# A change to a kernel

A Trainium2 kernel in raw Bass. Each change is traced through the code before it is run; then its result is given, and at the end why.

## The inputs

From the reference program:

~~~python
D_MODEL = 1024
BATCH = 1
SEQ = 512
DEPTH = 1
D_MIX = D_MODEL
D_REC = D_MIX // 2
D_ATT = D_MIX - D_REC
N_LRU_BLOCKS = 8
LRU_BLOCK = D_REC // N_LRU_BLOCKS
LRU_C = 8.0
CONV_WIDTH = 4
HEAD_DIM = 64
N_HEADS = D_ATT // HEAD_DIM
DILATED_PATTERNS = ((128, 1), (512, 4), (2048, 16))
ROPE_THETA = 10000.0
NORM_EPS = 1e-6
NEG_INF = -1e30
D_IN_PROJ = 2 * D_REC + 4 * D_ATT
SPLIT_IDX = (D_REC, 2 * D_REC, 2 * D_REC + D_ATT, 2 * D_REC + 2 * D_ATT, 2 * D_REC + 3 * D_ATT)
DEPTH_2 = 2
GRID_W = 64
CTX_LEN = 256
Q_BLOCK = 128
EPS = 1e-6
N_MOD = 6
A_HEADS = D_MODEL // 256
A_VDIM = 2 * HEAD_DIM
B_HEADS = D_MODEL // 128
B_KV_HEADS = B_HEADS // 4
B_GROUP = B_HEADS // B_KV_HEADS
A_Q = A_HEADS * 2 * HEAD_DIM
A_K = A_HEADS * 2 * HEAD_DIM
A_V = A_HEADS * A_VDIM
B_Q = B_HEADS * HEAD_DIM
B_K = B_KV_HEADS * HEAD_DIM
B_V = B_KV_HEADS * HEAD_DIM
EVEN_SPLITS = [A_Q, A_Q + A_K, A_Q + A_K + A_V, A_Q + A_K + A_V + B_Q, A_Q + A_K + A_V + B_Q + B_K]
MLA_NOPE = 64
def setup_inputs(seed=0):
    out = dict(first_inputs(seed))
    for name, value in second_inputs(seed + 1).items():
        if name != "x":
            out[name + "_2"] = value
    return out
def setup_inputs(seed=0):
    import zlib
    import numpy as np
    out = dict(_drawn_inputs(seed))
    spreads = {}
    factors = {'conv_b': 4.05,
     'b_rg_a': 8.0,
     'b_rg_x': 8.0,
     'b_ada_2': 4.578,
     'norm_mix_2': 3.808,
     'a_qk_norm_2': 6.244,
     'diff_lambda_2': 4.528,
     'a_subln_2': 2.972,
     'b_qk_norm_2': 8.0,
     'mla_q_norm_2': 8.0,
     'mla_kv_norm_2': 5.1,
     'mla_qk_norm_2': 8.0}
    for name, (base, spread) in spreads.items():
        noise = np.random.default_rng([zlib.crc32(name.encode()), seed]).standard_normal(out[name].shape)
        drawn = base * np.exp(spread * noise) if base else spread * noise
        out[name] = __import__('jax').numpy.asarray(drawn.astype(out[name].dtype))
    for name, factor in factors.items():
        out[name] = (out[name] * factor).astype(out[name].dtype)
    return out
~~~

## The kernel

This version passes the check below. Parts that the changes do not touch are left out, as marked.

~~~python
from contextlib import ExitStack
import numpy as np
import concourse.bass as bass
from concourse import mybir
ALU = mybir.AluOpType
ACT = mybir.ActivationFunctionType
F32 = mybir.dt.float32
FR = mybir.dt.float32r
I32 = mybir.dt.int32
U32 = mybir.dt.uint32
AX = mybir.AxisListType.X
D = 1024
# ... lines 13 to 35 left out
def constants():
    ident = np.eye(128, dtype=np.float32)
# ... lines 38 to 47 left out
    def grid(dim):
# ... lines 49 to 51 left out
        row, col = (t // 64).astype(np.float32), (t % 64).astype(np.float32)
# ... lines 53 to 59 left out
class Counts:
    def __init__(self, nc, ctx, known):
        self.nc, self.ctx, self.known = nc, ctx, known
        self.sems, self.n, self.found, self.bank = {}, {}, {}, {}
# ... lines 64 to 67 left out
    def up(self, name, *key, by=1):
        n = self.n[name] = self.n.get(name, 0) + by
        self.found[(name, *key)] = n
        return self.sem(name), by
# ... lines 72 to 77 left out
class Engine:
    def __init__(self, name, engine, counts):
        self.name, self.e, self.c, self.seen = name, engine, counts, {}
    def up(self, name, *key, by=1):
        return self.c.up(name, *key, by=by)
    def read(self, *label):
        return self.c.sem(f"read{self.c.bank[label][0]}"), 1
    def bank_of(self, label):
        return self.c.bank[label][0]
    def wait_ge(self, name, *key):
        if name == "read":
            b, v = self.c.bank[key]
            name = f"read{b}"
        elif name == "full":
            name = f"full{self.c.bank[key][0]}"
            v = self.c.value(name, key)
        else:
            v = self.c.value(name, key)
        if self.seen.get(name, 0) < v:
            self.e.wait_ge(self.c.sem(name), v)
            self.seen[name] = v
class Banks:
    def __init__(self, engine, counts):
        self.e, self.c, self.n = engine, counts, {}
    def fill(self, b, *label):
        n = self.n.get(b, 0)
        if n and self.e.seen.get(f"read{b}", 0) < n:
            self.e.e.wait_ge(self.c.sem(f"read{b}"), n)
            self.e.seen[f"read{b}"] = n
        self.n[b] = n + 1
        self.c.bank[label] = (b, n + 1)
        return b
    def full(self, *label):
        return self.e.up(f"full{self.c.bank[label][0]}", *label)
def program(nc, T, out, known):
    ctx = ExitStack()
    with ctx:
        C = Counts(nc, ctx, known)
        v, s, g, pe, sp = nc.vector, nc.scalar, nc.gpsimd, nc.tensor, nc.sync
        V, S, G, P, Q = (Engine("V", v, C), Engine("S", s, C), Engine("G", g, C), Engine("P", pe, C),
                         Engine("Q", sp, C))
        K = Banks(P, C)
        arena = nc.sbuf_tensor("AR", [128, 207 * 256], F32)
        AR = arena.__enter__()
        arena.__exit__(None, None, None)
        RWX = [ctx.enter_context(nc.sbuf_tensor("RW3", [128, 4096], FR))]
        ctx.enter_context(nc.sbuf_tensor("gap0", [128, 71 * 256], F32))
        RX = ctx.enter_context(nc.sbuf_tensor("RX", [128, 3200], FR))
        RA = ctx.enter_context(nc.sbuf_tensor("RA", [128, 1664], FR))
        ctx.enter_context(nc.sbuf_tensor("gap1", [128, 40 * 256 - 4864], F32))
        RW = [ctx.enter_context(nc.sbuf_tensor(f"RW{i}", [128, 4096], FR)) for i in range(3)] + RWX
        PS = ctx.enter_context(nc.psum_tensor("PS", [128, 8, 512], F32))
        psf = PS[:].rearrange("p b n -> p (b n)")
        def bank(b):
            return PS[:, b, :]
        class Region:
            def __init__(self, kb, size):
                self.at, self.end = int(kb * 256), int((kb + size) * 256)
# ... lines 136 to 143 left out
        GB = [AR[:, (24 + 4 * i) * 256:(28 + 4 * i) * 256] for i in range(4)]
        MS = Region(40, 4)
        RB0, RB1 = (AR[:, (44 + 4 * i) * 256:(48 + 4 * i) * 256] for i in range(2))
        M = Region(52, 11)
        XN0, H0, F0 = 63 * 256, 87 * 256, 111 * 256
        SLOT = [AR[:, (175 + 16 * i) * 256:(191 + 16 * i) * 256] for i in range(2)]
        SLOT += [AR[:, (111 + 16 * i) * 256:(127 + 16 * i) * 256] for i in range(4)] + [AR[:, 16 * 256:32 * 256]]
        XN6 = AR[:, XN0:XN0 + 24 * 256].rearrange("p (j d) -> p j d", j=6)
# ... lines 152 to 163 left out
        ident, sel, mask, inv = M.take(128), M.take(384), M.take(512), M.take(32)
# ... lines 165 to 174 left out
        MC = {j: M.take(16).rearrange("p (k m) -> p k m", m=2) for j in (0, 1, 3, 4)}
        MG = {1: M.take(16).rearrange("p (k m) -> p k m", m=2), 4: M.take(16).rearrange("p (k m) -> p k m", m=2)}
# ... lines 177 to 245 left out
        def slot_freed(e, slot, key):
# ... lines 247 to 255 left out
            elif kind == "oute":
                e.wait_ge("full", "oute", key[1], 5)
            elif kind == "outo":
                e.wait_ge("full", "outo", key[1], 3)
# ... lines 260 to 266 stand in the diff
                e.wait_ge("used1", key)
        RS, SSQ = {}, {}
        def rstd_mem(tag, n, tmp=None):
            tmp = st(3 * n) if tmp is None else tmp
# ... lines 271 to 303 left out
                e.wait_ge("full", "adab", l, j, ada_groups(l, j)[-1][0], 1)
# ... lines 305 to 317 left out
        def pe_ada_mm(l, j, h, b, k0=0, k1=8):
# ... lines 319 to 400 left out
        NORM = {"n1": (X, XN6, 4, 0, -1, (0, 1)), "nc": (CX, XN6[:, 4:6, :], 2, 4, 0, (0, 1)),
# ... lines 402 to 438 left out
        def pe_hT(tag, behind=None):
# ... lines 440 to 458 left out
        def dve_hT(tag):
            sh, sc = MC[NORM[tag][5][0]], MG[NORM[tag][5][1]]
# ... lines 461 to 470 left out
        def act_hT(tag):
            sh, sc = MC[NORM[tag][5][0]], MG[NORM[tag][5][1]]
            mod_wait(S, tag)
            n = 0
            for c in range(8):
                for pi, (j0, nj, m_) in enumerate(HTP[tag]):
                    n += 1
                    if n % 2 == 0:
                        S.wait_ge("full", "hT", tag, c, pi)
                        s.activation(hT_of(tag)[:, c, 128 * j0:128 * (j0 + nj)],
                                     bank(S.bank_of(("hT", tag, c, pi)))[:, 0:128 * nj], ACT.Identity,
                                     bias=sh[:, c, m_:m_ + 1], scale=sc[:, c, m_:m_ + 1])\
# ... lines 483 to 490 stand in the diff
                rest, self.fill = list(fill), []
                for i in range(n):
# ... lines 493 to 498 stand in the diff
                        uses = qp_use[r_]
                        u["cell"] = QP[r_][len(uses) % 2]
                        u["cell_before"] = uses[-2] if len(uses) >= 2 else None
                        uses.append((tag, i))
        def pool_attn(A):
            for i, u in enumerate(A.units):
                r_ = u["row"]
                if u["cell_before"]:
                    G.wait_ge("full", "sc", *u["cell_before"])
# ... lines 508 to 543 stand in the diff
                    nn = u["nk"] // 128
                    b = K.fill(6 + (i // 2 if A.mixed else i) % 2, "pv", A.tag, i)
                    P.wait_ge("read", "tr", A.tag, i)
                    u["vready"](P)
                    ptc = A.Pt[i % len(A.Pt)]
                    for k in range(nn):
                        m = pe.matmul(bank(b)[:, 0:128], ptc[:, 128 * k:128 * k + 128], u["v"](k), start=(k == 0),
                                      stop=(k == nn - 1))
                    m.then_inc(*K.full("pv", A.tag, i))
                i = step - 4
# ... lines 554 to 556 left out
        def act_exp(A, i):
            u = A.units[i]
            nk, p0 = u["nk"], 2 * (i % 2)
            pc = A.Pb[i % len(A.Pb)]
            if i >= 4:
                if A.units[i - 4].get("skip"):
                    S.wait_ge("mix2", A.tag, i - 3)
# ... lines 564 to 570 stand in the diff
            ex.then_inc(*(S.up("exp", A.tag, i) if A.masked else S.read("sc", A.tag, i)))
        def act_attn(A, fill=None):
            n = len(A.units)
            for step in range(n + 4):
                i = step - 1
                if A.mixed and 0 <= i < n and A.units[i].get("mix"):
                    pc = A.Pb[i % len(A.Pb)]
                    S.wait_ge("mixr", A.tag, i)
                    S.wait_ge("read", "sc", A.tag, i)
                    s.activation(pc[:, 0:A.units[i]["nk"]], pc[:, 0:A.units[i]["nk"]], ACT.Copy,
                                 scale=A.rd[:, i % 8:i % 8 + 1]).then_inc(*S.up("mixs", A.tag, i))
                if step < n:
                    act_exp(A, step)
                i = step - 2
                if 0 <= i < n and i % 2 == 0 and not A.units[i].get("skip"):
                    nk = A.units[i]["nk"]
                    if i >= len(A.Pt):
                        S.wait_ge("full", "pv", A.tag, i - len(A.Pt))
                    S.wait_ge("full", "tr", A.tag, i)
                    s.copy(A.Pt[i % len(A.Pt)][:, 0:nk], psf[:, 2048:2048 + nk]).then_inc(*S.read("tr", A.tag, i))
                i = step - 4
                if 0 <= i < n:
                    for it in A.fill[i]:
                        fill(it)
        def dve_max(A, i):
            u = A.units[i]
            nk, p0 = u["nk"], 2 * (i % 2)
            nm = A.mx[:, i % 8:i % 8 + 1]
            sc_ = psf[:, 512 * p0:512 * p0 + nk]
            V.wait_ge("full", "sc", A.tag, i)
            if i >= 8:
                V.wait_ge("exp", A.tag, i - 8) if A.masked else V.wait_ge("read", "sc", A.tag, i - 8)
            if A.masked:
                if i >= 4:
                    V.wait_ge("full", "tr", A.tag, i - 4)
                v.tensor_tensor_reduce(out=A.Pb[i % len(A.Pb)][:, 0:nk], in0=sc_, in1=mask[:, u["moff"]:u["moff"] + nk],
                                       scale=1.0, scalar=-3e38, op0=ALU.add, op1=ALU.max, accum_out=nm)\
                    .then_inc(*V.read("sc", A.tag, i))
                V.wait_ge("read", "sc", A.tag, i)
                v.tensor_scalar(nm, nm, -1.0, None, ALU.mult).then_inc(*V.up("mx", A.tag, i))
            else:
                v.tensor_reduce(nm, sc_, AX, ALU.max, negate=True).then_inc(*V.up("mx", A.tag, i))
        def dve_mid(A, i):
            rd = A.rd[:, i % 8:i % 8 + 1]
# ... lines 615 to 620 left out
        def dve_attn(A, fill=None):
            n = len(A.units)
            for step in range(n + 4):
# ... lines 624 to 629 left out
                if odd:
                    nk = A.units[i]["nk"]
                    pc, p_ = A.Pb[i % len(A.Pb)], A.Pb[(i - 1) % len(A.Pb)]
# ... lines 633 to 638 left out
                if 0 <= i < n and i % 2 and not A.units[i].get("skip"):
                    nk = A.units[i]["nk"]
                    k = i - (len(A.Pt) if not A.mixed else 2 * len(A.Pt))
                    if not A.mixed and i >= len(A.Pt):
                        V.wait_ge("full", "pv", A.tag, i - len(A.Pt))
                    if A.mixed and i >= 2:
                        V.wait_ge("full", "pv", A.tag, i - 2)
                    V.wait_ge("full", "tr", A.tag, i)
                    v.tensor_copy(A.Pt[i % len(A.Pt)][:, 0:nk], psf[:, 2048:2048 + nk])\
                        .then_inc(*V.read("tr", A.tag, i))
                i = step - 3
                if 0 <= i < n and not A.units[i].get("skip"):
                    u = A.units[i]
                    b, vo, dv = V.bank_of(("pv", A.tag, i)), u.get("vo", 0), u["dv"]
                    V.wait_ge("full", "pv", A.tag, i)
                    if A.mixed:
                        v.tensor_copy(u["out"], bank(b)[:, vo:vo + dv]).then_inc(*V.read("pv", A.tag, i))
                    else:
                        V.wait_ge("rd", A.tag, i)
                        v.tensor_scalar(u["out"], bank(b)[:, vo:vo + dv], A.rd[:, i % 8:i % 8 + 1], None, ALU.mult)\
                            .then_inc(*V.read("pv", A.tag, i))
                i = step - 4
# ... lines 661 to 680 stand in the diff
                for j in range(nts):
                    b = K.fill(n % 4, key, h, j)
                    n += 1
                    for c in range(8):
                        m = pe.matmul(bank(b), OT[:, c, 128 * j:128 * j + 128], w[:, c, :], start=(c == 0),
# ... lines 686 to 692 stand in the diff
                    dst = OT[:, c, 128 * j0:128 * (j0 + nj)]
                    if scale_blk is not None and c < 4:
                        s.activation(dst, src, ACT.Copy, scale=scale_blk).then_inc(*S.read("ot", key, k))
                    else:
# ... lines 697 to 703 stand in the diff
                    dst = OT[:, c, 128 * j0:128 * (j0 + nj)]
                    if scale_blk is not None and c < 4:
                        v.tensor_scalar(dst, src, scale_blk, None, ALU.mult).then_inc(*V.read("ot", key, k))
                    else:
                        v.tensor_copy(dst, src).then_inc(*V.read("ot", key, k))
# ... lines 709 to 711 left out
            for h in range(2):
                for j in range(nts):
                    gi = GB[1] if j < 4 else GB[2]
# ... lines 715 to 720 left out
        def pool_outproj(key, tmps):
            n = 0
            for h in range(2):
                for j in range(OUTP[key]):
                    dst = XALL[:, j, 512 * h:512 * h + 512]
                    G.wait_ge("read", key, h, j)
# ... lines 727 to 1075 left out
        units = []
# ... lines 1077 to 1085 left out
        fills = [("lru", i) for i in range(5)] + fine(-1, 2) + [("silu_gb", j) for j in range(4)]
# ... lines 1087 to 1220 left out
                v.scalar_tensor_tensor(mixb[:, j, :], mixb[:, j, :], RS["mix"][1][:, j:j + 1], GB[0], ALU.mult,
                                       ALU.mult).then_inc(*V.up("x1", j, 0))
# ... lines 1223 to 1225 left out
        QK = AR[:, F0:F0 + 14 * 768].rearrange("p (b t) -> p b t", b=14)
        VV = AR[:, F0 + 10752:F0 + 14592].rearrange("p (j n) -> p j n", j=6)
# ... lines 1228 to 1255 left out
        def dve_swap_mul(dst, src, tab, nh, q_, name, *key):
            dv = dst.rearrange("p (h r e f) -> p h r e f", h=nh, r=2, e=2)
# ... lines 1258 to 1268 left out
        behind = [(1, 4), (1, 5)]
# ... lines 1270 to 1338 left out
        def dve_even():
            for kind, *ij in EVEN:
                if kind == "hT":
                    dve_hT("ne")
                elif kind == "hn":
# ... lines 1344 to 1347 left out
                    r_ = RS[("h", i, j)][1]
# ... lines 1349 to 1369 left out
                    else:
                        t = v.tensor_tensor(heads(U_), heads(A_),
                                            gq4[:, tset, :].unsqueeze(1).broadcast_to([128, nh, 64]), ALU.mult)
# ... lines 1373 to 1378 left out
        def QK_ready(e):
            e.wait_ge("read", "hturn", *HTS[-1])
            e.wait_ge("read", "hturn", *HTS[-2])
        def VV_ready(e):
            e.wait_ge("vvb", 5)
# ... lines 1384 to 1389 stand in the diff
            for h in range(4):
                for c in range(2):
                    units.append(dict(q=QK[64 * c:64 * c + 64, h, 128 * j:128 * j + 128], k=QK[:, 4 + h, k0:k0 + nk],
                                      row=c, nk=nk, dv=128, ready=QK_ready, vready=VV_ready,
                                      v=lambda k, h=h, k0=k0: VV[:, k0 // 128 + k, 128 * h:128 * h + 128],
                                      out=O6[:, j, 128 * h:128 * h + 128], skip=(c == 0), mix=(c == 1)))
        ATA = Attn("ea", units, Pb4, PTb)
        units = []
        for j in range(6):
            k0, nk = (0, 768) if j < 4 else (512, 256)
            for h in range(8):
# ... lines 1401 to 1410 stand in the diff
        sq = AR[:, H0 + 4608:H0 + 5120]
        def pe_fillB(it):
            pass
        def act_fillB(it):
            if it[0] == "sq":
                j = it[1]
                S.wait_ge("read", "pv", "ea", 45)
                S.wait_ge("read", "pv", "ea", 47)
                if j:
                    S.wait_ge("sub", j - 1)
                s.activation(sq, O6[:, j, 0:512], ACT.Square).then_inc(*S.up("subsq", j))
            if it[0] == "rstd":
                act_rstd("sub")
        def dve_fillB(it):
# ... lines 1425 to 1433 left out
            if it[0] == "mul":
                j = it[1]
                o3 = O6[:, j, 0:512].rearrange("p (h f) -> p h f", f=128)
                V.wait_ge("rs", "sub")
                v.tensor_tensor(o3, o3, RS["sub"][1][:, 4 * j:4 * j + 4].unsqueeze(2).broadcast_to([128, 4, 128]),
# ... lines 1439 to 1449 stand in the diff
        MLAST = {0: "oute", 1: "outo"}
        XDRAM = {0: T["x_rows"], 1: out.rearrange("a t d -> (a t) d")}
# ... lines 1452 to 1455 left out
        PIECE_AT = {l: {p: i for i, p in enumerate(PIECES[l])} for l in range(2)}
        lt, tk = AR[0:16, H0 + 768:H0 + 1536], AR[0:48, H0:H0 + 512]
        vals, idxu = AR[0:48, H0 + 512:H0 + 576], AR[0:48, H0 + 576:H0 + 640].bitcast(U32)
        idxf = AR[0:48, H0 + 640:H0 + 704]
        def dims(l):
            return (6, 96, 96) if l == 0 else (4, 64, 128)
        def moe_mem(l):
            R = dims(l)[1]
# ... lines 1464 to 1475 left out
        def raw_half(key, hf):
            w = weight(key)
            nk = w.shape[1] // 2
# ... lines 1479 to 1494 left out
        def pe_topk(l):
            nts = dims(l)[0]
# ... lines 1497 to 1523 left out
        def dve_topk(l):
            nts = dims(l)[0]
# ... lines 1526 to 1566 left out
        def act_aff(l):
            nts = dims(l)[0]
# ... lines 1569 to 1618 left out
        def pe_experts(l):
            nts, R, Mc = dims(l)
            xs, yo, ac, xF, aF, XT = moe_mem(l)
            nb_ = 0
            def use(key, outs, op):
                for hf in range(2):
                    i = PIECE_AT[l][(key, hf)]
                    k0 = 4 * key[3] + 2 * hf
# ... lines 1627 to 1719 left out
        def dve_experts(l):
            nts, R, Mc = dims(l)
# ... lines 1722 to 1774 left out
        def pe_experts1():
            xs = moe_mem(1)[0]
            nb_ = 0
            for kind, e, h in moe_order():
# ... lines 1779 to 1792 left out
                else:
# ... lines 1794 to 1802 left out
                    for c in range(4):
                        op = aF1[e % 2][:, c, 64 * h:64 * h + 64] if kind == "down" else xF1[e % 2][:, 4 * h + c, :]
                        for q_ in range(2):
                            m = pe.matmul(bank(b)[64 * q_:64 * q_ + 64, :], op, w[:, c, 512 * q_:512 * q_ + 512],
                                          start=(h == 0 and c == 0), stop=(h == 1 and c == 3),
                                          tile_position=(0, 64 * q_))
# ... lines 1809 to 1857 left out
        def pool_experts(l):
            nts, R, Mc = dims(l)
            xs, yo, ac, xF, aF, XT = moe_mem(l)
            def gather(e):
# ... lines 1862 to 1865 left out
                g.indirect_dma_start(xs[e % 3], None, T["h_rows"],
                                     bass.IndirectOffsetOnAxis(ap=IDX[0:R, e:e + 1], axis=0))\
                    .then_inc(*G.up(f"gath{e % 3}", l, e, by=16))
            def scatter(e):
                if l == 0:
                    G.wait_ge("read", "down", l, e, 0)
                    G.wait_ge("read", "down", l, e, 1)
                else:
                    G.wait_ge("read", "down1", e)
                G.wait_ge("xw", l)
                if e:
                    G.wait_ge("scat", l, e - 1)
                g.indirect_dma_start(XDRAM[l], bass.IndirectOffsetOnAxis(ap=IDX[0:R, e:e + 1], axis=0), yo[e % 2], None,
                                     compute_op=ALU.add).then_inc(*G.up("scat", l, e, by=16))
            G.wait_ge("read", MLAST[l], 1, OUTP[MLAST[l]] - 1)
# ... lines 1881 to 1886 left out
        def act_moe(l):
            tag = f"m{l}"
            if l:
                S.wait_ge("full", "route", 0, 0)
# ... lines 1891 to 1897 stand in the diff
            s.preload_act_table_set("exp_and_others")
            act_experts1() if l else act_experts(l)
        def dve_moe(l):
            tag = f"m{l}"
            res_wait(V, MLAST[l])
# ... lines 1903 to 1922 left out
        def sp_moe(l):
            nts = dims(l)[0]
# ... lines 1925 to 2004 left out
        def dve_odd():
# ... lines 2006 to 2035 left out
            for i, (j0, nj) in enumerate(((0, 4), (4, 2))):
                V.wait_ge("full", "ck", i)
                v.tensor_scalar(ckT[:, 128 * j0:128 * (j0 + nj)], bank(6 + i)[:, 0:128 * nj], col("mla_kv_norm_2"), None,
                                ALU.mult).then_inc(*V.read("ck", i))
        STM = [(AR[:, o_:o_ + 512], AR[:, p_:p_ + 384], AR[:, p_ + 384:p_ + 512], AR[:, p_ + 512:p_ + 544])
               for o_, p_ in ((XN0 + 4096, XN0 + 4608), (H0 + 4608, H0 + 5120), (F0 + 15808, XN0 + 5152))]
        UP = [(j, False) for j in range(6)] + [(j, True) for j in range(4)]
        def up_free(e, gi, k):
            n = 10 * gi + k - 3
            if n >= 0:
                e.wait_ge("full", "ut", n // 10, n % 10)
            else:
                e.wait_ge("full", "ck", 1)
# ... lines 2049 to 2055 stand in the diff
                b = K.fill(6, "ut", gi, k)
                P.wait_ge("upU", gi, k)
                if not UP[k][1]:
                    P.wait_ge("upk", gi, k)
                U_ = STM[(10 * gi + k) % 3][1]
                for h in range(4):
                    m = pe.transpose(bank(b)[0:96, 128 * h:128 * h + 128], U_[:, 96 * h:96 * h + 96], ident)
                m.then_inc(*K.full("ut", gi, k))
            if i < 10:
                j, isq = UP[i]
                b = K.fill(7, "up", gi, i)
                if isq:
                    weight_wait(P, ("qup",))
                    w = weight(("qup",))
                    for c in range(2):
                        P.wait_ge("read", "cq", c)
                    for c in range(2):
                        m = pe.matmul(bank(b)[:, 0:384], cqT[:, c, 128 * j:128 * j + 128],
                                      w[:, c, 384 * gi:384 * gi + 384], start=(c == 0), stop=(c == 1))
                else:
                    weight_wait(P, ("kvup",))
                    w = weight(("kvup",))
                    for c in range(2):
                        P.wait_ge("read", "ck", c)
                    m = pe.matmul(bank(b), ckT[:, 128 * j:128 * j + 128], w[:, 0, 512 * gi:512 * gi + 512], start=True,
                                  stop=True)
                m.then_inc(*K.full("up", gi, i))
        def act_up(gi, i):
            if 0 <= i - 3 < 10:
                k = i - 3
                j, isq = UP[k]
                grp_free(S, gi)
                S.wait_ge("full", "ut", gi, k)
                s.copy(GRP[gi % 2][0 if isq else 1][:, :, 128 * j:128 * j + 128],
                       bank(6)[0:96, :].rearrange("p (h t) -> p h t", h=4)).then_inc(*S.read("ut", gi, k))
            if i < 10:
                j, isq = UP[i]
                A_, U_, W_, q_ = STM[(10 * gi + i) % 3]
                up_free(S, gi, i)
                S.wait_ge("full", "up", gi, i)
                if isq:
                    s.copy(A_[:, 0:384], bank(7)[:, 0:384]).then_inc(*S.up("upA", gi, i))
                    s.activation(U_, bank(7)[:, 0:384], ACT.Square).then_inc(*S.read("up", gi, i))
                else:
                    s.copy(A_, bank(7)).then_inc(*S.up("upA", gi, i))
                    s.activation(U_[:, 0:256].rearrange("p (h f) -> p h f", h=4),
                                 bank(7).rearrange("p (h f) -> p h f", h=4)[:, :, 0:64], ACT.Square)\
                        .then_inc(*S.read("up", gi, i))
            if 0 <= i - 1 < 10:
                k = i - 1
                n_ = 8 if UP[k][1] else 4
                q_ = STM[(10 * gi + k) % 3][3]
                S.wait_ge("upa", gi, k)
                s.activation(q_[:, 8 + n_:8 + 2 * n_], q_[:, 8:8 + n_], ACT.Ln).then_inc(*S.up("upy"))
                S.wait_ge("upy")
                s.activation(q_[:, 8 + n_:8 + 2 * n_], q_[:, 8 + n_:8 + 2 * n_], ACT.Exp, scale=-0.5)\
                    .then_inc(*S.up("upy", gi, k))
        def dve_up(gi, i):
# ... lines 2114 to 2168 left out
        def pool_up(gi, i):
            k = i - 1
            if 0 <= k < 10 and not UP[k][1]:
                j = UP[k][0]
                A_, U_, W_, q_ = STM[(10 * gi + k) % 3]
                grp_free(G, gi)
                G.wait_ge("read", "up", gi, k)
                g.tensor_copy(GRP[gi % 2][2][:, j, :].rearrange("p (h f) -> p h f", h=4),
                              A_.rearrange("p (h f) -> p h f", h=4)[:, :, 64:128]).then_inc(*G.up("upv", gi, j))
                G.wait_ge("kr", 5)
# ... lines 2179 to 2201 stand in the diff
            pe_bcols()
            pe_ada(-1, 0, 7)
            pe_ada(-1, 1, 6)
# ... lines 2205 to 2209 left out
            pe_attn(AT1, pe_fill1)
            pe_ybT()
            pe_wout()
# ... lines 2213 to 2219 stand in the diff
            pe_ada(1, 2, 7)
            pe_hT("no")
# ... lines 2222 to 2232 stand in the diff
            dve_bcols()
            dve_ada(-1, 0)
            dve_ada(-1, 1)
# ... lines 2236 to 2245 left out
            dve_attn(AT1, dve_fill1)
# ... lines 2247 to 2252 left out
            dve_tables()
            dve_even()
            V.wait_ge("full", "even", 4, 5)
# ... lines 2256 to 2262 stand in the diff
            dve_moe(0)
            dve_ada(1, 1)
            V.wait_ge("xr", 0)
            dve_norm("no")
            dve_ada(1, 2)
            dve_hT("no")
            dve_tables_odd()
# ... lines 2270 to 2279 stand in the diff
            act_loads()
            s.preload_act_table_set("natural_log_exp_and_others")
            act_silu()
# ... lines 2283 to 2292 left out
            act_attn(AT1, act_fill1)
# ... lines 2294 to 2297 left out
            act_rstd("mix")
            s.preload_act_table_set("natural_log_exp_and_others")
            act_grid()
            S.wait_ge("x1", 3)
            act_norm("ne")
            act_even()
# ... lines 2304 to 2310 stand in the diff
            s.preload_act_table_set("natural_log_exp_and_others")
            S.wait_ge("xr", 0)
            act_norm("no")
            act_hT("no")
            act_gmt()
# ... lines 2316 to 2325 stand in the diff
            g.memset(WAX, 0.0).then_inc(*G.up("wax0", 0))
            g.memset(sl, 0.0).then_inc(*G.up("slz"))
            g.memset(sl2, 0.0).then_inc(*G.up("slz", 0))
# ... lines 2329 to 2340 stand in the diff
            for i, (key, src) in enumerate(LOADS):
                slot, no, (k, n) = LOAD_AT[key]
                if i == 1:
                    sp_loads()
                    Q.wait_ge("d0", "x")
# ... lines 2346 to 2351 left out
                if key == ("ada", 1, 2, 1):
                    Q.wait_ge("scat", 0, 15)
                    sp.dma_start(XALL, T["x_rows"].rearrange("(j p) d -> p j d", p=128))\
                        .then_inc(*Q.up("xr", 0, by=16))
                if slot == 2 and key[0:2] in (("ada", 0), ("ada", 1)) or key[0:2] in (("gate", 0), ("up", 0)):
                    Q.wait_ge("full", "oute", 1, 5)
# ... lines 2358 to 2364 stand in the diff
                sp.dma_start(dst if len(src.shape) == 2 else dst.rearrange("p (c n) -> p c n", c=k), src).then_inc(*Q.up(f"w{slot}", key, by=16))
            Q.wait_ge("scat", 1, 15)
        tensor()
# ... lines 2368 to 2398 left out
~~~

## The check

Each version is built for the chip and then run in the instruction-level simulator with its race detector on. The run must end, and the outputs must be finite and agree with the reference within bounds. A version can fail by a data race, a semaphore race, a deadlock, NaN or inf, wrong values, a read of memory that it has not written, or a refusal by the build. The simulator fills memory that was never written with NaN and refuses most reads of bytes that still belong to an earlier tile. The race detector takes semaphore waits and drains, with what follows from them, as order. Queue order serves between TensorE's matmuls and transposes, except in the row-tile case below; on another engine it does not order a compute instruction's write after an earlier compute instruction's read, whatever the distance. It also counts as data races, when nothing orders them, two engines on one PSUM bank and 32-partition quadrant, reads included; two matmuls from different row tiles of one tiling mode into one bank and quadrant; and two Pool instructions in which different Q7 cores both read or both write the same 16 partitions, the cores being counted from each operand's start partition. A wait on an engine's compute instruction covers its earlier compute instructions. Most reads of SBUF or PSUM bytes last written under another tensor's name are refused, padding included.

## Change 1, to the kernel above

~~~diff
--- before.py
+++ after.py
@@ -260,7 +260,7 @@
             elif kind == "odd":
                 e.wait_ge("full", "odd", 5)
             elif kind in ("qup", "kvup"):
-                e.wait_ge("full", "pv", "o3", 15)
+                e.wait_ge("full", "up", 3, 9)
             elif key[1] == 0:
                 e.wait_ge("split", key, 1)
             else:
@@ -483,8 +483,9 @@
                             .then_inc(*S.read("hT", tag, c, pi))
         qp_use = [[], []]
         class Attn:
-            def __init__(self, tag, units, Pb, Pt, masked=False, fill=()):
+            def __init__(self, tag, units, Pb, Pt, masked=False, fill=(), fills=None, Rb=None):
                 self.tag, self.units, self.Pb, self.Pt, self.masked = tag, units, Pb, Pt, masked
+                self.Rb = Rb
                 self.mx, self.den, self.rd = st(16), st(8), st(8)
                 self.mixed = bool(units[-1].get("mix"))
                 n = len(units)
@@ -493,6 +494,8 @@
                     k = -(-len(rest) // (n - i))
                     self.fill.append(rest[:k])
                     rest = rest[k:]
+                if fills is not None:
+                    self.fill = [fills.get(i, []) for i in range(n)]
                 for i, u in enumerate(units):
                     r_ = u.get("row")
                     if r_ is not None:
@@ -508,36 +511,43 @@
                 u["ready"](G)
                 G.wait_ge("qz", 0)
                 g.tensor_copy(u["cell"][64 * r_:64 * r_ + 64, :], u["q"]).then_inc(*G.up("qp", A.tag, i))
+        def pe_scores(A, i):
+            u = A.units[i]
+            p0, nk = 2 * (i % 2), u["nk"]
+            K.fill(p0, "sc", A.tag, i)
+            if nk > 512:
+                K.fill(p0 + 1, "sc2", A.tag, i)
+                K.n[p0 + 1] -= 1
+            u["ready"](P)
+            if u.get("row") is not None:
+                P.wait_ge("qp", A.tag, i)
+            q = u["cell"] if u.get("row") is not None else u["q"]
+            for a in range(0, nk, 512):
+                e_ = min(nk, a + 512)
+                m = pe.matmul(PS[:, p0 + a // 512, 0:e_ - a], q, u["k"][:, a:e_], start=True, stop=True)
+            m.then_inc(*K.full("sc", A.tag, i))
+        def pe_turn_p(A, i, behind=None):
+            pc = A.Pb[i % len(A.Pb)]
+            K.fill(4, "tr", A.tag, i)
+            if A.units[i].get("mix"):
+                P.wait_ge("mix2", A.tag, i)
+            else:
+                P.wait_ge("exp", A.tag, i) if A.masked else P.wait_ge("read", "sc", A.tag, i)
+            for k in range(A.units[i]["nk"] // 128):
+                m = pe.transpose(PS[:, 4 + k // 4, 128 * (k % 4):128 * (k % 4) + 128],
+                                 pc[:, 128 * k:128 * k + 128], ident)
+            if behind is not None:
+                k = A.units[i]["nk"] // 128
+                m = pe.transpose(PS[:, 4 + k // 4, 128 * (k % 4):128 * (k % 4) + 128], behind, ident)
+            m.then_inc(*K.full("tr", A.tag, i))
         def pe_attn(A, fill=None):
             n = len(A.units)
             for step in range(n + 4):
                 if step < n:
-                    i, u = step, A.units[step]
-                    p0, nk = 2 * (i % 2), u["nk"]
-                    K.fill(p0, "sc", A.tag, i)
-                    if nk > 512:
-                        K.fill(p0 + 1, "sc2", A.tag, i)
-                        K.n[p0 + 1] -= 1
-                    u["ready"](P)
-                    if u.get("row") is not None:
-                        P.wait_ge("qp", A.tag, i)
-                    q = u["cell"] if u.get("row") is not None else u["q"]
-                    for a in range(0, nk, 512):
-                        e_ = min(nk, a + 512)
-                        m = pe.matmul(PS[:, p0 + a // 512, 0:e_ - a], q, u["k"][:, a:e_], start=True, stop=True)
-                    m.then_inc(*K.full("sc", A.tag, i))
+                    pe_scores(A, step)
                 i = step - 2
                 if 0 <= i < n and not A.units[i].get("skip"):
-                    pc = A.Pb[i % len(A.Pb)]
-                    K.fill(4, "tr", A.tag, i)
-                    if A.units[i].get("mix"):
-                        P.wait_ge("mix2", A.tag, i)
-                    else:
-                        P.wait_ge("exp", A.tag, i) if A.masked else P.wait_ge("read", "sc", A.tag, i)
-                    for k in range(A.units[i]["nk"] // 128):
-                        m = pe.transpose(PS[:, 4 + k // 4, 128 * (k % 4):128 * (k % 4) + 128],
-                                         pc[:, 128 * k:128 * k + 128], ident)
-                    m.then_inc(*K.full("tr", A.tag, i))
+                    pe_turn_p(A, i)
                 i = step - 3
                 if 0 <= i < n and not A.units[i].get("skip"):
                     u = A.units[i]
@@ -564,7 +574,7 @@
                 else:
                     S.wait_ge("full", "tr", A.tag, i - 4)
             if i >= 8:
-                S.wait_ge("rd", A.tag, i - 8)
+                S.wait_ge("rd", A.tag, i - 8 + (i % 2 == 0 and A.Rb is not None))
             S.wait_ge("mx", A.tag, i)
             ex = s.activation(pc[:, 0:nk], pc[:, 0:nk] if A.masked else psf[:, 512 * p0:512 * p0 + nk], ACT.Exp,
                               bias=A.mx[:, i % 8:i % 8 + 1], accum_out=A.den[:, i % 8:i % 8 + 1])
@@ -661,20 +671,126 @@
                 if 0 <= i < n:
                     for it in A.fill[i]:
                         fill(it)
+        def pool_pairs(A, fill=None):
+            n = len(A.units)
+            for step in range(n + 4):
+                if step < n and A.units[step].get("row") is not None:
+                    u = A.units[step]
+                    r_ = u["row"]
+                    if u["cell_before"]:
+                        G.wait_ge("full", "sc", *u["cell_before"])
+                    u["ready"](G)
+                    G.wait_ge("qz", 0)
+                    if step >= 4 and step % 2 == 0:
+                        G.wait_ge("rb", A.tag, step - 3)
+                    g.tensor_copy(u["cell"][64 * r_:64 * r_ + 64, :], u["q"]).then_inc(*G.up("qp", A.tag, step))
+                i = step - 2
+                if i % 2 and 0 <= i < n:
+                    if A.units[i].get("row") is not None:
+                        G.wait_ge("qp", A.tag, min(step, n - 1))
+                    G.wait_ge("rd", A.tag, i)
+                    if i >= 4:
+                        G.wait_ge("full", "tr", A.tag, i - 4)
+                    g.tensor_copy(A.Rb[i // 2 % 2].rearrange("p (r f) -> p r f", r=2),
+                                  A.rd[:, (i - 1) % 8:(i - 1) % 8 + 2].unsqueeze(2).broadcast_to([128, 2, 64]))\
+                        .then_inc(*G.up("rb", A.tag, i))
+                i = step - 4
+                if 0 <= i < n:
+                    for it in A.fill[i]:
+                        fill(it)
+        def pe_pairs(A, fill=None):
+            n = len(A.units)
+            for step in range(n + 4):
+                if step < n:
+                    pe_scores(A, step)
+                i = step - 2
+                if 0 <= i < n:
+                    if i % 2:
+                        P.wait_ge("rb", A.tag, i)
+                    pe_turn_p(A, i, A.Rb[i // 2 % 2] if i % 2 else None)
+                i = step - 3
+                if i % 2 and 0 <= i < n:
+                    nn = A.units[i]["nk"] // 128
+                    b = K.fill(6 + i // 2 % 2, "pv", A.tag, i)
+                    P.wait_ge("read", "tr", A.tag, i)
+                    A.units[i]["vready"](P)
+                    for k in range(nn):
+                        for r_ in range(2):
+                            u = A.units[i - 1 + r_]
+                            ptc = A.Pt[(i - 1 + r_) % len(A.Pt)]
+                            m = pe.matmul(bank(b)[64 * r_:64 * r_ + 64, 0:128], u["v"](k),
+                                          ptc[:, 128 * k:128 * k + 128], start=(k == 0), stop=(k == nn - 1),
+                                          tile_position=(0, 64 * r_))
+                    m.then_inc(*K.full("pv", A.tag, i))
+                i = step - 4
+                if 0 <= i < n:
+                    for it in A.fill[i]:
+                        fill(it)
+        def pt_free(e, A, i):
+            k = i - len(A.Pt)
+            if k >= 0:
+                e.wait_ge("read" if k % 2 else "full", "pv", A.tag, k + 1 - k % 2)
+        def act_pairs(A, fill=None):
+            n = len(A.units)
+            for step in range(n + 4):
+                i = step - 2
+                if i % 2 and 0 <= i < n:
+                    nk = A.units[i]["nk"] + 128
+                    pt_free(S, A, i)
+                    S.wait_ge("full", "tr", A.tag, i)
+                    s.copy(A.Pt[i % len(A.Pt)][:, 0:nk], psf[:, 2048:2048 + nk]).then_inc(*S.read("tr", A.tag, i))
+                if step < n:
+                    act_exp(A, step)
+                i = step - 4
+                if 0 <= i < n:
+                    for it in A.fill[i]:
+                        fill(it)
+        def dve_pairs(A, fill=None):
+            n = len(A.units)
+            for step in range(n + 4):
+                if step < n:
+                    dve_max(A, step)
+                i = step - 1
+                if i % 2 and 0 <= i < n:
+                    a = (i - 1) % 8
+                    V.wait_ge("read", "sc", A.tag, i - 1)
+                    V.wait_ge("read", "sc", A.tag, i)
+                    if i >= 8:
+                        V.wait_ge("rb", A.tag, i - 8)
+                    v.reciprocal(A.rd[:, a:a + 2], A.den[:, a:a + 2]).then_inc(*V.up("rd", A.tag, i))
+                i = step - 2
+                if i % 2 == 0 and 0 <= i < n:
+                    nk = A.units[i]["nk"]
+                    pt_free(V, A, i)
+                    V.wait_ge("full", "tr", A.tag, i)
+                    v.tensor_copy(A.Pt[i % len(A.Pt)][:, 0:nk], psf[:, 2048:2048 + nk])\
+                        .then_inc(*V.read("tr", A.tag, i))
+                i = step - 4
+                if i % 2 and 0 <= i < n:
+                    b = V.bank_of(("pv", A.tag, i))
+                    nk = A.units[i]["nk"]
+                    V.wait_ge("read", "tr", A.tag, i)
+                    V.wait_ge("full", "pv", A.tag, i)
+                    v.tensor_tensor(A.units[i]["out"], bank(b)[:, 0:128], A.Pt[i % len(A.Pt)][:, nk:nk + 128], ALU.mult)\
+                        .then_inc(*V.read("pv", A.tag, i))
+                if 0 <= i < n:
+                    for it in A.fill[i]:
+                        fill(it)
         OUTP = {"oute": 6, "outo": 4}
-        def ot_parts(nts):
-            return [(c, j0, nj) for c in range(8) for (j0, nj) in ([(0, 4), (4, 2)] if nts == 6 else [(0, 4)])]
+        def ot_parts(key):
+            return [(c, j0, nj) for c in range(4) for (j0, nj) in ((0, 4), (4, 2))] if key == "oute" else []
         def pe_outproj(key, O, OT):
             nts = OUTP[key]
-            for k, (c, j0, nj) in enumerate(ot_parts(nts)):
+            for k, (c, j0, nj) in enumerate(ot_parts(key)):
                 b = K.fill(4 + k % 2, "ot", key, k)
                 for j in range(nj):
                     m = pe.transpose(bank(b)[:, 128 * j:128 * j + 128], O[:, j0 + j, 128 * c:128 * c + 128], ident)
                 m.then_inc(*K.full("ot", key, k))
             n = 0
-            k = len(ot_parts(nts))
-            P.wait_ge("read", "ot", key, k - 1)
-            P.wait_ge("read", "ot", key, k - 2)
+            k = len(ot_parts(key))
+            if k:
+                P.wait_ge("read", "ot", key, k - 1)
+                P.wait_ge("read", "ot", key, k - 2)
             for h in range(2):
                 weight_wait(P, (key, h))
                 w = weight((key, h))
@@ -686,7 +802,7 @@
                                       stop=(c == 7))
                     m.then_inc(*K.full(key, h, j))
         def act_outproj(key, OT, scale_blk):
-            for k, (c, j0, nj) in enumerate(ot_parts(OUTP[key])):
+            for k, (c, j0, nj) in enumerate(ot_parts(key)):
                 if k % 2 == 0:
                     S.wait_ge("full", "ot", key, k)
                     src = bank(S.bank_of(("ot", key, k)))[:, 0:128 * nj]
@@ -697,7 +813,7 @@
                         s.copy(dst, src).then_inc(*S.read("ot", key, k))
         def dve_outproj(key, OT, scale_blk, tmps, l):
             nts = OUTP[key]
-            for k, (c, j0, nj) in enumerate(ot_parts(nts)):
+            for k, (c, j0, nj) in enumerate(ot_parts(key)):
                 if k % 2:
                     V.wait_ge("full", "ot", key, k)
                     src = bank(V.bank_of(("ot", key, k)))[:, 0:128 * nj]
@@ -1384,6 +1500,8 @@
         O6 = XN6
         Pb4 = [AR[:, H0 + 768 * i:H0 + 768 * i + 768] for i in range(4)]
         PTb = [AR[:, H0 + 3072 + 768 * i:H0 + 3840 + 768 * i] for i in range(2)]
+        RbA = [AR[:, H0 + 4096 + 128 * i:H0 + 4224 + 128 * i] for i in range(2)]
+        OT = AR[:, F0:F0 + 6144].rearrange("p (c t) -> p c t", c=8)
         units = []
         for j in range(6):
             k0, nk = (0, 768) if j < 4 else (512, 256)
@@ -1401,10 +1519,10 @@
                 r = h % 2
                 kb_ = 12 if h // 4 == r else 13
                 units.append(dict(q=QK[64 * r:64 * r + 64, 8 + h // 2, 128 * j:128 * j + 128],
-                                  k=QK[:, kb_, k0:k0 + nk], row=r, vo=64 * (h // 4), nk=nk, dv=64, ready=QK_ready,
-                                  vready=VV_ready, v=lambda k, k0=k0: VV[:, k0 // 128 + k, 512:640],
-                                  out=O6[:, j, 512 + 64 * h:576 + 64 * h]))
-        ATB = Attn("eb", units, Pb4, PTb,
+                                  k=QK[:, kb_, k0:k0 + nk], row=r, nk=nk, ready=QK_ready, vready=VV_ready,
+                                  v=lambda k, h=h, k0=k0: VV[:, k0 // 128 + k, 512 + 64 * (h // 4):576 + 64 * (h // 4)],
+                                  out=OT[:, 4 + h // 2, 128 * j:128 * j + 128]))
+        ATB = Attn("eb", units, Pb4, [AR[:, H0 + 3072:H0 + 4096], GB[0], GB[3]], Rb=RbA,
                    fill=[("sq", j) for j in range(6)] + [("rstd",)] + [("mul", j) for j in range(6)])
         ssA, gsc = st(24), st(1)
         rstd_mem("sub", 24)
@@ -1439,11 +1557,10 @@
                                 ALU.mult).then_inc(*V.up("subo", j))
         def dve_gsc():
             v.tensor_scalar(gsc, col("a_subln_2"), 1.0 - LAM0, None, ALU.mult).then_inc(*V.up("gsc", 0))
-        OT = AR[:, F0:F0 + 6144].rearrange("p (c t) -> p c t", c=8)
         tmps = [AR[:, H0 + 512 * i:H0 + 512 * i + 512] for i in range(2)]
         def pe_oute():
             P.wait_ge("subo", 5)
-            P.wait_ge("read", "pv", "eb", 46)
+            P.wait_ge("read", "pv", "eb", 45)
             P.wait_ge("read", "pv", "eb", 47)
             pe_outproj("oute", O6, OT)
         norm_mem("m0")
@@ -1891,7 +2008,6 @@
                 S.wait_ge("full", "route", 0, 1)
             s.dma_start(wrt.rearrange("p (h c) e -> p h (c e)", h=2), T["w_router_2"][l].rearrange("(h p c) e -> p h (c e)", h=2, c=4)).then_inc(*S.up("rt", l, by=16))
             res_wait(S, MLAST[l])
-            S.wait_ge("full", "ot", MLAST[l], len(ot_parts(OUTP[MLAST[l]])) - 1)
             act_norm(tag)
             act_hT(tag)
             act_aff(l)
@@ -2049,7 +2165,7 @@
                 e.wait_ge("full", "odd", 5)
         def grp_free(e, gi):
             if gi >= 2:
-                e.wait_ge("full", "pv", f"o{gi - 2}", 15)
+                e.wait_ge("full", "pv", "o", 16 * (gi - 2) + 15)
         def pe_up(gi, i):
             if 0 <= i - 3 < 10:
                 k = i - 3
@@ -2179,23 +2295,24 @@
                 G.wait_ge("upr", gi, k)
                 g.tensor_copy(U_.rearrange("p (h f) -> p h f", h=4)[:, :, 64:96],
                               krn[:, j, :].unsqueeze(1).broadcast_to([128, 4, 32])).then_inc(*G.up("upk", gi, k))
-        O4 = XN6
-        OT4 = AR[:, F0:F0 + 4096].rearrange("p (c t) -> p c t", c=8)
-        ATO = []
+        OT4 = AR[:, XN0:XN0 + 4096].rearrange("p (c t) -> p c t", c=8)
+        units, fills = [], {}
         for gi in range(4):
             def ready(e, gi=gi):
                 e.wait_ge("read", "ut", gi, 9)
             def vready(e, gi=gi):
                 e.wait_ge("upv", gi, 5)
             qTg, kTg, Vg = GRP[gi % 2]
-            units = []
-            for hh in range(4):
+            for hp in range(2):
                 for j in range(4):
-                    units.append(dict(q=qTg[:, hh, 128 * j:128 * j + 128], k=kTg[:, hh, :], nk=768, dv=64,
-                                      vo=64 * (hh % 2), ready=ready, vready=vready,
-                                      v=lambda k, hh=hh, Vg=Vg: Vg[:, k, 128 * (hh // 2):128 * (hh // 2) + 128],
-                                      out=O4[:, j, 256 * gi + 64 * hh:256 * gi + 64 * hh + 64]))
-            ATO.append(Attn(f"o{gi}", units, Pb4, PTb, fill=[("up", gi + 1, i) for i in range(13)] if gi < 3 else []))
+                    for hh in (2 * hp, 2 * hp + 1):
+                        units.append(dict(q=qTg[:, hh, 128 * j:128 * j + 128], k=kTg[:, hh, :], nk=768, ready=ready,
+                                          vready=vready, v=lambda k, hh=hh, Vg=Vg: Vg[:, k, 64 * hh:64 * hh + 64],
+                                          out=OT4[:, 2 * gi + hp, 128 * j:128 * j + 128]))
+            if gi < 3:
+                for i in range(13):
+                    fills.setdefault(16 * gi + i * 11 // 13, []).append(("up", gi + 1, i))
+        ATO = Attn("o", units, Pb4, [GB[0], GB[2], GB[3]], fills=fills, Rb=RbA)
         norm_mem("m1")
         def tensor():
             pe_cols()
@@ -2213,7 +2330,7 @@
             pe_hT("nc")
             pe_even()
             pe_attn(ATA)
-            pe_attn(ATB, pe_fillB)
+            pe_pairs(ATB, pe_fillB)
             pe_oute()
             pe_moe(0)
             pe_ada(1, 1, 6)
@@ -2222,11 +2339,10 @@
             pe_odd()
             for i in range(13):
                 pe_up(0, i)
-            for gi in range(4):
-                pe_attn(ATO[gi], lambda it: pe_up(it[1], it[2]))
-            P.wait_ge("read", "pv", "o3", 14)
-            P.wait_ge("read", "pv", "o3", 15)
-            pe_outproj("outo", O4, OT4)
+            pe_pairs(ATO, lambda it: pe_up(it[1], it[2]))
+            P.wait_ge("read", "pv", "o", 61)
+            P.wait_ge("read", "pv", "o", 63)
+            pe_outproj("outo", None, OT4)
             pe_moe(1)
         def vector():
             dve_silu()
@@ -2256,7 +2372,7 @@
             V.wait_ge("full", "hturn", *HTS[-1])
             dve_attn(ATA)
             V.wait_ge("full", "pv", "ea", 47)
-            dve_attn(ATB, dve_fillB)
+            dve_pairs(ATB, dve_fillB)
             dve_gsc()
             V.wait_ge("gsc", 0)
             dve_outproj("oute", OT, gsc, tmps, 0)
@@ -2270,10 +2386,7 @@
             dve_odd()
             for i in range(13):
                 dve_up(0, i)
-            for gi in range(4):
-                if gi:
-                    V.wait_ge("full", "pv", f"o{gi - 1}", 15)
-                dve_attn(ATO[gi], lambda it: dve_up(it[1], it[2]))
+            dve_pairs(ATO, lambda it: dve_up(it[1], it[2]))
             dve_outproj("outo", OT4, None, tmps, 1)
             dve_moe(1)
         def scalar():
@@ -2304,7 +2417,7 @@
             S.wait_ge("full", "even", 4, 5)
             act_attn(ATA)
             S.wait_ge("full", "pv", "ea", 47)
-            act_attn(ATB, act_fillB)
+            act_pairs(ATB, act_fillB)
             S.wait_ge("gsc", 0)
             act_outproj("oute", OT, gsc)
             act_moe(0)
@@ -2316,10 +2429,7 @@
             act_odd()
             for i in range(13):
                 act_up(0, i)
-            for gi in range(4):
-                if gi:
-                    S.wait_ge("full", "pv", f"o{gi - 1}", 15)
-                act_attn(ATO[gi], lambda it: act_up(it[1], it[2]))
+            act_pairs(ATO, lambda it: act_up(it[1], it[2]))
             act_outproj("outo", OT4, None)
             act_moe(1)
         def gpsimd():
@@ -2329,12 +2439,12 @@
             g.memset(RB0, 0.0).then_inc(*G.up("rb0", 0))
             pool_attn(AT1)
             pool_attn(ATA)
-            pool_attn(ATB)
+            pool_pairs(ATB, lambda it: None)
             pool_outproj("oute", tmps)
             pool_experts(0)
-            for gi in range(4):
-                for i in range(13):
-                    pool_up(gi, i)
+            for i in range(13):
+                pool_up(0, i)
+            pool_pairs(ATO, lambda it: pool_up(it[1], it[2]))
             pool_outproj("outo", tmps)
             pool_experts(1)
         def sync():
@@ -2358,7 +2468,7 @@
                 if slot == 6:
                     Q.wait_ge("xw", 0)
                 if slot >= 2 and key[0:3] == ("ada", 1, 5) or key[0:2] in (("gate", 1), ("up", 1)):
-                    Q.wait_ge("full", "outo", 1, 3)
+                    Q.wait_ge("full", "pv", "o", 63)
                 if no:
                     slot_freed(Q, slot, users[slot][no - 1])
                 dst = SLOT[slot][:, 0:k * n]
~~~

### Trace

1. Hunks in diff order.
 - `slot_freed` for qup/kvup: now waits `full up 3,9`.
 - `Attn`: new `fills` and `Rb`. `pe_scores` and `pe_turn_p` are factored out of `pe_attn`, with an optional `behind` transpose.
 - `act_exp`: `rd` index shifted for even units when `Rb` is set.
 - New `pool_pairs`, `pe_pairs`, `pt_free`, `act_pairs`, `dve_pairs`: semaphores `qp`, `rb`, `rd`; bank 4/5 `tr`; bank 6/7 `pv`; banks 0 to 3 `sc`.
 - `ot_parts` by key: 8 parts for oute, none for outo.
 - `RbA`, `OT` moved up; ATB gets three `Pt` buffers (H0+3072, GB[0], GB[3]) and writes `OT` directly.
 - `pe_oute` waits pv 45 and 47; one wait dropped in `act_moe`.
 - `grp_free` uses tag "o"; one 64-unit `ATO` with a `fills` dict; `OT4` moves to XN0.
 - The engine programs call the pair routines, and Pool runs `pool_up` as fills. The sync queue waits `full pv o 63`.

2. Pair indices. `rd` is raised for odd i only. `act_exp` for i=8 waits `rd` 1 (8-8+1), and for i=9 waits `rd` 1. Both keys exist. The reciprocal for i=9 writes columns 0:2 after `rb` 1. For i=7 it covers columns 6:8, inside the 8 columns.

3. Does the extra transpose fit? With nk=768, k=6 gives bank 5, columns 256:384, so psf 2816:2944. `act_pairs` copies 2048:2048+896, which matches. With nk=256 it lands in bank 4, columns 256:384. The 896 columns fit in the 1024-wide `Pt` buffers. Closed.

4. `Pt` reuse with three slots. The even i=4 copy on VectorE waits `read pv` 1, which covers both PE's use and the multiply. The odd i=5 copy on ScalarE waits `full pv` 3, and unit 2's buffer is read by PE in that pair. `pt_free` closes reuse in both parities.

5. Column tiles: `tile_position=(0, 64 * r_)` with output partitions 0:64 and 64:128 of one bank. Both have row position 0, so they are different column tiles, not row tiles. The PSUM page of the Trainium skill makes `has_written` per quadrant, so the two interleaved groups, each with its own start, do not clear each other. The multiply has one PSUM input (the bank) and one SBUF input (`Pt`), which is legal.

6. Pool core conflicts: `qp` at start partition 64 uses cores 0 to 3 on partitions 64:128, while `rb` uses cores 4 to 7 there. The `rb` copy waits `qp` of the current step. The next even step waits `rb` step-3: step 4 waits `rb` 1, issued at step 3. Closed.

7. ATB schedule without PE fills. P at step s writes scores s, transpose s-2, and at even s the pair product s-3. V reads that product at s+1, as `i = step - 4`. The next fill of the same pv bank is at step s+4. `pe_fillB` is `pass`, so P never needs the read sooner. No cycle is seen here.

8. ATO differs: `pe_pairs(ATO, lambda it: pe_up(it[1], it[2]))` puts `K.fill(6, "ut", ...)` and `K.fill(7, "up", ...)` between pair products. From `fills.setdefault(16 * gi + i * 11 // 13, [])`, the first group's items are: unit 0 has up 0 and 1, unit 1 has up 2, unit 2 has up 3 (33//13=2), unit 3 has up 4, unit 4 has up 5. Can P refill bank 6 or 7 while the latest pair product is still unread?

9. P by hand.
 - Step 4: pair product i=1 goes to bank 6+0=6. The fill for unit 0 runs up(1,0) and up(1,1), both only on bank 7, whose earlier contents are "up" results read by ScalarE. No pair product is in bank 7 yet.
 - Step 5: i=2 is even, so there is no product. up(1,2) fills bank 7 after up(1,1)'s read.
 - Step 6: scores 6, transpose 4, then i=3: `b = K.fill(6 + i // 2 % 2, "pv", A.tag, i)` gives bank 7. Then `i = step - 4` is 2 and `pe_up(1,3)` runs. Its ut part takes bank 6, last used by pv 1, which V reads at step 5. Its up part does `K.fill(7, "up", 1, 3)`.

10. `Banks.fill` on that last call: `n = self.n.get(b, 0)` now includes pv 3, and P executes `self.e.e.wait_ge(self.c.sem(f"read{b}"), n)`. The final increment needed is the read of pv 3, since each earlier fill of bank 7 had one read. Only `V.read("pv", A.tag, 3)` supplies it.

11. Where does V issue that read? In `dve_pairs`, under `i = step - 4`, so i=3 falls at step 7. Step 7 opens with `if step < n: dve_max(A, step)`, n=64, whose first wait is `V.wait_ge("full", "sc", A.tag, 7)`. That is raised by `pe_scores(A, 7)`, which P issues at step 7, after the step 6 fill. P step 6 waits for V's read of pv 3. That read stands behind `dve_max` 7, which waits for P step 7. The ring is P then V then P.

12. Could another path open it? The full count for score 7 is on bank 2, one above score 5, so an older count cannot satisfy it. V executes its queue in order, so the read cannot pass the wait. The omitted `dve_up` lines matter little: even if V passes its step 6 fill freely, it blocks at step 7. The former routine read the product at `i = step - 3`, the same step P wrote it and before the fills, so its refill had no such dependence.

13. Later steps have the same shape. At P step 8 the product i=5 goes to bank 6 and `pe_up(1,5)` opens with `K.fill(6, "ut", 1, 2)`, again needing V's step 9 read behind `dve_max` 9.

14. Remaining places. `OT4` over XN0 and the dropped `full ot` wait in `act_moe` depend partly on omitted norm code. No fault is shown by the printed lines. With outo having no ot parts, the `if k:` guard keeps the negative keys away.

15. Weighing: steps 2 to 7 show no earlier fault, and the even-layer pairs can finish. The cycle of steps 9 to 11 does not depend on timing and is met in the first ATO group at step 6. The forecast is a deadlock of TensorE on the read count of bank 7 against VectorE on score 7.

Verdict before the run: it deadlocks (chance of passing: 4 in 100).

### Result

The version deadlocked.

~~~text
DeadlockException: Deadlock detected!
simulate(): machine quiescent with 34 timeline(s) still parked — deadlock:
  core 0 I-12549: parked on SemWait { wait: SyncWait { sync_type: semaphore, id: 119, ant_name: Some("s_full2"), wait_mode: sem_ge_imm, wait_value: Some(89), wait_reg: None }, receive_overhead_ns: 7 }
  core 0 I-16143: parked on SemWait { wait: SyncWait { sync_type: semaphore, id: 101, ant_name: Some("s_full7"), wait_mode: sem_ge_imm, wait_value: Some(123), wait_reg: None }, receive_overhead_ns: 8 }
  core 0 I-17293: parked on SemWait { wait: SyncWait { sync_type: semaphore, id: 105, ant_name: Some("s_read7"), wait_mode: sem_ge_imm, wait_value: Some(123), wait_reg: None }, receive_overhead_ns: 35 }
[cut]
~~~

## Trying a fix

Steps 9 to 12 found this fault. The printed `s_full2` 89 is VectorE's wait for score 7. `s_full7` 123 fits ScalarE awaiting up(1,3), `s_read7` 123 Pool awaiting its read; TensorE's own wait is apparently cut. The product must be read at `step - 3`, before the fills.

~~~diff
--- before.py
+++ after.py
@@ -766,5 +766,5 @@
                     v.tensor_copy(A.Pt[i % len(A.Pt)][:, 0:nk], psf[:, 2048:2048 + nk])\
                         .then_inc(*V.read("tr", A.tag, i))
-                i = step - 4
+                i = step - 3
                 if i % 2 and 0 <= i < n:
                     b = V.bank_of(("pv", A.tag, i))
@@ -774,4 +774,5 @@
                     v.tensor_tensor(A.units[i]["out"], bank(b)[:, 0:128], A.Pt[i % len(A.Pt)][:, nk:nk + 128], ALU.mult)\
                         .then_inc(*V.read("pv", A.tag, i))
+                i = step - 4
                 if 0 <= i < n:
                     for it in A.fill[i]:
~~~

VectorE now reads product 3 in its step 6, after score 6 and transpose 4, both issued by TensorE before that product, and ahead of both engines' fills. Later steps repeat this order, and `pt_free` still finds its reads earlier in the queue. No count or buffer changes. The remaining risk is what the deadlock hid: the left-out `dve_up`, the norm that writes over `OT4`, and loads released by `full pv o 63` while the last multiply reads `GB[0]`. Chance of passing: 70 in 100.

The patched version passed the check.

The run passes, which confirms the ring is gone. It cures the fault and keeps the pair scheme; it was not run on a chip. It gives up the step of slack before VectorE reads a product. "Must be read at `step - 3`" is too strong: likely, running the fills in `pe_pairs` after `pe_scores` but before the new product would serve too. Concerning `dve_up`, the norm and the loads behind `full pv o 63`, the try rested on left-out lines: the run shows that they pass the check, but the printed code does not show why.

## Why change 1 failed

The deciding rule comes from the code: each queue blocks at its wait, so the read that frees a bank may not stand behind a wait for work that the refilling queue issues later. The old `dve_attn` kept to it by reading each product before that step's fills. The PSUM page of the Trainium skill calls VectorE's queue strict FIFO, and the TensorE page lets only LDWEIGHTS be pulled ahead, so a chip would hang too. That is not run.

The trace in hindsight. The trace's forecast was right. Steps 9 to 11 decided it, with the right bank, product and score. Step 12 could not see the `dve_up` lines, but it argues the case either way. Step 14 left open what omitted norm code does. The failing run stopped before the outo projection and `act_moe(1)`; the patched version ran both and passed. Step 13's second place, product 5 against `ut 1,2` on bank 6, has the same shape, and the same moved read mends it: VectorE now reads product 5 at step 8, ahead of `dve_max(A, 9)`.

To carry over. When a software pipeline moves the read of a shared buffer later, check whether the producer's queue waits to refill that buffer before it issues something that the reader's queue waits for ahead of the read.
